# A change to a kernel

A Trainium2 kernel in raw Bass for eight cores. Each change is traced through the code before it is run; then its result is given, and at the end why.

## The inputs

From the reference program:

~~~python
D_MODEL = 1024
BATCH = 8
SEQ = 2048
DEPTH = 2
DEC_BATCH = 128
DEC_SEQ = 1
PAST_LEN = 16384
PAGE_SIZE = 128
N_MIXERS = 2
N_CONV_LAYERS = (DEPTH + 1) // 2
N_GMLP_LAYERS = DEPTH // 2
CONV_WIDTH = 31
CONV_CTX = CONV_WIDTH - 1
GMLP_CHUNK = 128
GMLP_WIDTH = 2 * D_MODEL
GMLP_GROUPS = 8
GMLP_GROUP_DIM = GMLP_WIDTH // GMLP_GROUPS
D_FF = -(-8 * D_MODEL // (3 * 256)) * 256
EPS = 1e-6
kernel_name = "hybrid_conformer_conv_chunk_gmlp_adaln_step"
def setup_inputs(seed: int = 0) -> dict:
    key = jax.random.key(seed)
    ks = iter(jax.random.split(key, 40))
    f32 = jnp.float32
    nrm = lambda shape, s: jax.random.normal(next(ks), shape, f32) * s
    gain = lambda shape: 1.0 + nrm(shape, 0.02)
    D, E, F, C, G = D_MODEL, GMLP_WIDTH, D_FF, GMLP_CHUNK, GMLP_GROUPS
    NA, NB = N_CONV_LAYERS, N_GMLP_LAYERS
    return {
        "x_prompt": nrm((BATCH, SEQ, D), 1.0),
        "x_sample": nrm((DEC_BATCH, DEC_SEQ, D), 1.0),
        "c_prompt": nrm((BATCH, D), 1.0),
        "c_sample": nrm((DEC_BATCH, D), 1.0),
        "state_conv": nrm((NA, DEC_BATCH, CONV_CTX, D), 0.5),
        "w_ada": nrm((DEPTH, D, 6 * D), 0.5 * D ** -0.5),
        "b_ada": nrm((DEPTH, 6 * D), 0.02),
        "norm_mix_g": gain((DEPTH, D)),
        "norm_ffn_g": gain((DEPTH, D)),
        "final_norm_g": gain((D,)),
        "conv_w_pw1": nrm((NA, D, 2 * D), D ** -0.5),
        "conv_b_pw1": nrm((NA, 2 * D), 0.02),
        "conv_w_dw": nrm((NA, CONV_WIDTH, D), CONV_WIDTH ** -0.5),
        "conv_b_dw": nrm((NA, D), 0.02),
        "conv_ln_g": gain((NA, D)),
        "conv_ln_b": nrm((NA, D), 0.02),
        "conv_w_pw2": nrm((NA, D, D), D ** -0.5),
        "conv_b_pw2": nrm((NA, D), 0.02),
        "gmlp_w_in": nrm((NB, D, 2 * E), D ** -0.5),
        "gmlp_b_in": nrm((NB, 2 * E), 0.02),
        "gmlp_ln_g": gain((NB, E)),
        "gmlp_ln_b": nrm((NB, E), 0.02),
        "gmlp_w_s": nrm((NB, G, C, C), C ** -0.5),
        "gmlp_b_s": gain((NB, G, C)),
        "gmlp_w_out": nrm((NB, E, D), E ** -0.5),
        "gmlp_b_out": nrm((NB, D), 0.02),
        "ffn_w_gate": nrm((DEPTH, D, F), D ** -0.5),
        "ffn_w_up": nrm((DEPTH, D, F), D ** -0.5),
        "ffn_w_down": nrm((DEPTH, F, D), F ** -0.5),
    }
~~~

## The kernel

This version passes the check below. Parts that the changes do not touch are left out, as marked.

~~~python
import contextlib
import numpy as np
import concourse.bass as bass
import concourse.mybir as mybir
from concourse.bass_utils import run_bass_kernel_spmd
F32 = mybir.dt.float32
BF16 = mybir.dt.bfloat16
I32 = mybir.dt.int32
AF = mybir.ActivationFunctionType
ALU = mybir.AluOpType
AX = mybir.AxisListType
NCORES = 8
D = 1024
KC = 8
SEQ = 2048
NT = 512
NTI = 4
NS = 16
E = 2048
EC = 16
# ... lines 21 to 27 left out
UNIT_CHUNKS = (4, 4, 4, 2, 4, 4)
NU = len(UNIT_CHUNKS)
# ... lines 30 to 34 left out
_o = 0
for _n, _w in PP_LAYOUT:
# ... lines 37 to 42 stand in the diff
        self.n = 0
        self.known = known
        self.seen = {}
    def did(self, *key):
        self.n += 1
        self.seen[key] = self.n
        return self.sem, 1
# ... lines 50 to 55 left out
    def at(self, *key):
        assert not self.known or key in self.known, key
        return self.sem, self.known.get(key, 1)
# ... lines 59 to 62 left out
        self.engine = engine
        self.past = {}
    def wait_ge(self, sem, value):
        if self.past.get(sem.name, 0) < value:
            self.past[sem.name] = value
            self.engine.wait_ge(sem, value)
# ... lines 69 to 78 stand in the diff
    p = [('ada', 0, j, h) for j in (1, 0) for h in (0, 1)] + [('pw1', h) for h in range(4)]
# ... lines 80 to 101 left out
    def step(self, n=1):
        for _ in range(n):
            while self.q:
                if next(self.q[0][1], self) is self:
                    self.q.pop(0)
                    continue
                break
    def finish(self, tag):
        while any(t == tag for t, _ in self.q):
            for _ in self.q[0][1]:
                pass
            self.q.pop(0)
def stages():
    out = []
    emit = out.append
    bank_n = [0, 0]
    kept = set()
    bg = Background()
    def bank():
        while True:
            b = bank_n[0] % 8
            bank_n[0] += 1
            if b not in kept:
                return b
# ... lines 126 to 138 left out
    def steps(g, n):
        for _ in range(n):
            next(g, None)
# ... lines 142 to 171 left out
    def sample_norm(nid):
        emit(('snsq', nid))
        yield
        yield
        emit(('sn', nid, bank()))
        yield
    def ada(l, j, h, b=None):
# ... lines 179 to 237 stand in the diff
            for k in ('d',) if lastu else ('g', 'u', 'd'):
                free((k, l, u))
        if last is not None and l == 0:
            last(NTI - 1)
# ... lines 242 to 315 left out
    for _ in n0:
# ... lines 317 to 327 left out
    sg = conv_sample()
# ... lines 329 to 332 left out
    c0 = dw_half(0)
# ... lines 334 to 353 left out
    for _ in c0:
# ... lines 355 to 365 left out
    for _ in ln0:
# ... lines 367 to 371 left out
    steps(c1, 2)
    emit(('csp',))
    e0, e1 = e_tile(0), e_tile(1)
    for k in range(5):
        steps(e0, 2 if k < 3 else 1)
# ... lines 377 to 382 stand in the diff
        steps(c1, 1)
        steps(f0, 3)
    for _ in c1:
        pass
    for _ in f0:
        pass
    ln1 = ln_half(1)
    steps(ln1, 1)
# ... lines 391 to 411 stand in the diff
    bg.add(('f', 3), norm(('f', 3)))
    for h in range(2):
        free(('pw2', h))
    def before(u):
        if 1 <= u <= 3:
            emit(('gset', u - 1, bank(), bank()) if u == 3 else ('gset', u - 1))
# ... lines 418 to 424 stand in the diff
        bank_n[1] += 1
# ... lines 426 to 461 left out
    for _ in sample_norm('g'):
# ... lines 463 to 491 left out
    ffn_phase(1, last=last1)
# ... lines 493 to 496 left out
def lay_program(known):
# ... lines 498 to 537 left out
    XS = sb("XS", [128, KC, NS])[:, :, :]
    PP = sb("PP", [128, NPP])
    ONES = sb("ONESB", [128, 128], BF16)[:, :]
# ... lines 541 to 545 left out
    ST2 = sb("ST2", [128, 3 * NS])
# ... lines 547 to 551 left out
    PS = nc.alloc_psum_tensor("PS", [128, 8, 512], F32)
    made = {}
    def at(name, kb, shape, dt=F32):
        lo = int(kb * 1024)
        size = int(np.prod(shape[1:])) * (4 if dt == F32 else 2)
        assert lo % 32 == 0 and lo + size <= TEMP, (name, kb)
        if (name, lo) not in made:
            v = nc.alloc_sbuf_tensor_at("%s_%d" % (name, len(made)), list(shape), dt, offset=WORK + lo)
            made[name, lo] = v[tuple(slice(None) for _ in shape)]
        return made[name, lo]
# ... lines 562 to 577 left out
    W = {}
    SLOT_OF = {}
    for st in ORDER:
# ... lines 581 to 592 left out
    def xc(t, c):
        return X[:, c, t * NT:(t + 1) * NT]
    def x3(t, a=0, b=KC):
        return X[:, a:b, t * NT:(t + 1) * NT]
    def modcol(j, c):
        return MOD[:, j, c, 0:1]
    def mods(j):
        return MOD[:, j, :, 1:1 + NS]
# ... lines 601 to 607 left out
    SG = at("SG", 16, [128, NT])
# ... lines 609 to 619 left out
    HBS = at("HBS", 19.5, [128, KC, NS], BF16)
    BBS = at("BBS", 19.75, [128, KC, NS], BF16)
    BBR = [at("BBR", kb, [128, 4, KC, 256], BF16) for kb in (28.5, 45.5)]
    BBC = [[at("BBC", kb + 8 * k, [128, 4, 4, 256], BF16) for k in range(2)] for kb in (0, 28.5)]
    LN = [[at("LN", kb, [128, 256]) for kb in kbs] for kbs in ((78.25, 79.25, 80.25), (82.5, 83.5, 78.5))]
    TT = [at("TT", 78.5 + 2 * i, [128, NT]) for i in range(2)]
# ... lines 626 to 642 stand in the diff
    MX = [at("MX", 79.5 + 2 * i, [128, NT]) for i in range(2)]
    FRS = at("fRS", 53.5, [128, NT])
    FSQ = at("fSQ", 57.5, [128, KC, NT], BF16)
# ... lines 646 to 667 stand in the diff
    names += ['x%d' % i for i in range(5)]
# ... lines 669 to 673 left out
    C = {n: Count((known or {}).get(n, {})) for n in names}
    PE, ACT, DVE, POOL = C['pe_done'], C['act_done'], C['dve_done'], C['pool_done']
# ... lines 676 to 678 left out
    def x_there(nid, c):
        l, t = nid
        if l == 'c':
            return C['x%d' % (c // 4)].at() if t == 0 else C['x%d' % (t + 1)].at()
# ... lines 683 to 689 stand in the diff
        def fill(b, who):
            for w in empty.get(b, ()):
                pe.wait_ge(*w)
            empty[b] = who
        def group(out, pairs, start=True, stop=True):
            n = len(pairs)
            for i, (a, m) in enumerate(pairs):
                ins = pe.engine.matmul(out, lhsT=a, rhs=m, start=(start and i == 0), stop=(stop and i == n - 1))
            return ins
        for st in ORDER:
# ... lines 700 to 779 left out
            elif k in ('sln', 'svn'):
                _, b1, b2 = st
# ... lines 782 to 788 left out
            elif k == 'se':
# ... lines 790 to 794 left out
                for m in range(KC):
                    w, o = W['pw2', m // 4], m % 4 * 128
# ... lines 797 to 852 stand in the diff
                    fill(b, [DVE.at('r', hb)])
                    pe.wait_ge(*DVE.at('wt'))
                    for gg in range(4):
                        ins = group(PS[:, b, gg * 128:(gg + 1) * 128], [(ONES, WT[:, hb * 4 + gg, :])])
                    ins.then_inc(*PE.did('r', hb))
            elif k == 'v':
                _, t, q, b0 = st
                H = norm_out(('g', t))
# ... lines 861 to 864 left out
                for nb in range(4):
                    cols = slice(nb * 512, (nb + 1) * 512)
# ... lines 867 to 928 left out
            elif k == 'ldn':
                _, h, m0, banks, hid = st
                n = UNIT_CHUNKS[-1]
                cols = slice(h * 256, h * 256 + 256)
                pe.wait_ge(*weights(('d', 1, NU - 1)))
# ... lines 934 to 940 stand in the diff
                _, h, b = st
                fill(b, [ACT.at('lln', h)])
                pe.wait_ge(*ACT.at('lsq', h, 4))
                group(PS[:, b, 0:256], [(ONES, FSH[:, h, c, :]) for c in range(KC)]).then_inc(*PE.did('lsum', h))
    def scalar(act):
# ... lines 946 to 950 left out
        for st in ORDER:
            k = st[0]
            if k == 'start':
                act.wait_ge(*C['cin'].at())
                a.activation(out=CS, in_=CIN, func=AF.Silu).then_inc(*ACT.did('cs'))
            elif k == 'nsq':
                _, nid, c = st
# ... lines 958 to 974 stand in the diff
                    act.wait_ge(*DVE.at('vn', 3, 3))
                elif nid in (('h', 2), ('h', 3)):
                    act.wait_ge(*PE.at('um', 3, EC - 1))
                H = norm_out(nid)
                a.activation(out=H[:, c:c + 4, :], in_=x3(nid[1], c, c + 4), func=AF.Square).then_inc(*ACT.did('nsq', nid, c))
            elif k == 'nrs':
                nid = st[1]
                act.wait_ge(*PE.at('nsum', nid))
# ... lines 983 to 989 stand in the diff
                    act.wait_ge(*PE.at('st', 1, 15))
                elif nid[0] == 'f' and nid[1] > 1:
                    act.wait_ge(*DVE.at('nst', ('f', nid[1] - 1), KC - 1))
                root(norm_rs(nid), PS[:, st_bank[nid], :], ('nln', nid), 1.0 / D).then_inc(*ACT.did('nrs', nid))
            elif k == 'nfin':
# ... lines 995 to 998 left out
                ho, hi = norm_out(nid)[:, c, :], norm_tm(nid, c)
                if n['chunks']:
                    ho = ho.rearrange("p (n q s) -> p q n s", n=4, q=4)
                    hi = hi.rearrange("p (q n s) -> p q n s", n=4, q=4)
                a.activation(out=ho, in_=hi, func=AF.Identity,
# ... lines 1004 to 1013 stand in the diff
                act.wait_ge(*PE.at('sn', s))
# ... lines 1015 to 1019 left out
            elif k == 'z':
                _, t, j, bg, bv = st
# ... lines 1022 to 1077 left out
            elif k == 'sln':
                act.wait_ge(*DVE.at('sln', 'sums'))
                root(ST2[:, NS:2 * NS], ST2[:, 2 * NS:3 * NS], ('sln', 'ln'), 1.0).then_inc(*ACT.did('sln', 'rs'))
                act.wait_ge(*DVE.at('sln'))
# ... lines 1082 to 1113 stand in the diff
                    act.wait_ge(*PE.at('v', t, q, 2 * hf_ + 1))
# ... lines 1115 to 1121 stand in the diff
            elif k == 'sv':
                for c in range(EC):
                    act.wait_ge(*PE.at('sv', c))
# ... lines 1125 to 1131 stand in the diff
                root(ST2[:, 2 * NS:3 * NS], ST2[:, NS:2 * NS], ('svn', 'ln'), 1.0).then_inc(*ACT.did('svn', 'rs'))
            elif k == 'um':
                _, t, c, b1, b, i = st
# ... lines 1135 to 1139 left out
            elif k == 'su':
# ... lines 1141 to 1143 left out
                for m in range(4):
                    ins = a.activation(out=UF[i][:, m * NS:(m + 1) * NS], in_=PS[:, b, m * NS:(m + 1) * NS],
                                       func=AF.Gelu_apprx_tanh, bias=ppc('binu', 4 * h + m))
                ins.then_inc(*ACT.did('su', h))
            elif k == 'o':
                _, t, m, b = st
                act.wait_ge(*PE.at('o', t, m))
                act.wait_ge(*(DVE.at('o', t, m - 2) if m > 1 else DVE.at('um', t, EC - 1)))
                act.wait_ge(*DVE.at('der', 1, 1))
                a.activation(out=MX[m % 2], in_=PS[:, b, :], func=AF.Identity, bias=dercol(1, m),
# ... lines 1154 to 1160 stand in the diff
                a.activation(out=FSQ[:, c:c + 4, :], in_=x3(t, c, c + 4), func=AF.Square).then_inc(*ACT.did('fsq', t, c))
            elif k == 'frs':
                t = st[1]
                act.wait_ge(*PE.at('fsum', t))
# ... lines 1165 to 1171 stand in the diff
                act.wait_ge(*PE.at('sfin'))
                act.wait_ge(*DVE.at('fout', 0, KC - 1))
                root(FRS[:, 0:NS], PS[:, st[1], 0:NS], ('sfln',), 1.0 / D).then_inc(*ACT.did('sfrs'))
            elif k == 'ldn':
                _, h, m0, banks, hid = st
# ... lines 1177 to 1185 left out
    def vector(dve):
        v = dve.engine
        def tt(out, in0, in1, op):
            return v.tensor_tensor(out=out, in0=in0, in1=in1, op=op)
# ... lines 1190 to 1193 left out
        def stt(out, in0, s, in1, op0, op1):
            return v.scalar_tensor_tensor(out=out, in0=in0, scalar=s, in1=in1, op0=op0, op1=op1)
        def step(ins, *key):
            ins.then_inc(*DVE.did(*key))
            dve.wait_ge(*DVE.at(*key))
# ... lines 1199 to 1202 left out
        for st in ORDER:
# ... lines 1204 to 1226 left out
            elif k == 'nst':
# ... lines 1228 to 1234 left out
                if c >= lag:
                    dve.wait_ge(*ACT.at('nfin', nid, c - lag))
                stt(norm_tm(nid, c), xc(nid[1], c), dercol(dj, c), norm_rs(nid), ALU.mult, ALU.mult).then_inc(*DVE.did('nst', nid, c))
            elif k == 'sn':
                s = st[1]
                H, rs, t3, dj, jsh = SNORM[s]
# ... lines 1241 to 1247 stand in the diff
                step(tt(t3, t3, ders(dj), ALU.mult), 'sn2', s)
                tt(H, t3, mods(jsh), ALU.add).then_inc(*DVE.did('sn', s))
            elif k == 'z':
                _, t, j, bg, bv = st
# ... lines 1252 to 1260 left out
                sg, pv = (a.rearrange("p (q s) -> p q s", q=4) for a in (SG, PS[:, bv, :]))
# ... lines 1262 to 1349 left out
            elif k == 'se':
                b = st[1]
                dve.wait_ge(*PE.at('se'))
                dve.wait_ge(*ACT.at('nfin', ('c', 3), KC - 1))
                dve.wait_ge(*DVE.at('der', 0, 1))
                step(tt(TTS, PS[:, b, 0:KC * NS].rearrange("p (c n) -> p c n", c=KC), mods(2), ALU.mult), 'se', 'read')
# ... lines 1356 to 1403 stand in the diff
                    dve.wait_ge(*C['tril'].at())
                    tt(WT, WT, TRILB.unsqueeze(1).broadcast_to([128, 8, 128]), ALU.mult).then_inc(*DVE.did('wt'))
# ... lines 1406 to 1409 left out
                else:
                    dve.wait_ge(*C['bs'].at())
                    for hb in range(2):
                        dve.wait_ge(*PE.at('r', hb))
                        for gg in range(4):
                            g = hb * 4 + gg
                            for c in (2 * g + 1, 2 * g):
                                ins = stt(R[:, c, :], PS[:, st[2 + hb], gg * 128:(gg + 1) * 128], ppc('glnb', c), R[:, 2 * g, :],
                                          ALU.mult, ALU.add)
                        ins.then_inc(*DVE.did('r', hb))
# ... lines 1420 to 1427 stand in the diff
                        ins = v.bn_stats(out=s[:, 6 * i:6 * i + 6], in_=V[:, i * 512:(i + 1) * 512])
                        ins.then_inc(*DVE.did('bn', t, q, i))
# ... lines 1430 to 1435 left out
                step(ts(hv, var, -0.5, ALU.mult), 'vs4', t, q)
# ... lines 1437 to 1450 stand in the diff
                dve.wait_ge(*PE.at('um', t, c))
                dve.wait_ge(*DVE.at('r', 1))
                mx = MX[i]
                if mx_user[t, c] is not None:
                    dve.wait_ge(*DVE.at(*mx_user[t, c]))
                stt(mx.rearrange("p (q t) -> p q t", q=4), PS[:, b, :].rearrange("p (q t) -> p q t", q=4), ppc('glng', c),
# ... lines 1457 to 1463 stand in the diff
                dve.wait_ge(*ACT.at('su', h))
                dve.wait_ge(*DVE.at('svm'))
                tt(UMS[:, 4 * h:4 * h + 4, :], UF[i][:, 0:4 * NS].rearrange("p (m n) -> p m n", m=4),
                   VF[:, 4 * h:4 * h + 4, :], ALU.mult).then_inc(*DVE.did('su', h))
# ... lines 1468 to 1472 left out
            elif k == 'so':
# ... lines 1474 to 1476 left out
                t3 = UF[i % 2][:, 0:2 * NS].rearrange("p (m n) -> p m n", m=2)
                step(tt(t3, PS[:, b, 0:2 * NS].rearrange("p (m n) -> p m n", m=2), mods(2)[:, 2 * i:2 * i + 2, :], ALU.mult),
                     'so', i, 'read')
                step(tt(t3, t3, ders(1)[:, 2 * i:2 * i + 2, :], ALU.add), 'so', i, 1)
                tt(XS[:, 2 * i:2 * i + 2, :], XS[:, 2 * i:2 * i + 2, :], t3, ALU.add).then_inc(*DVE.did('so', i))
# ... lines 1482 to 1488 stand in the diff
                for c in range(KC):
                    ins = stt(XS[:, c, :], XS[:, c, :], ppc('fng', c), FRS[:, 0:NS], ALU.mult, ALU.mult)
                ins.then_inc(*DVE.did('sfin'))
            elif k == 'ldn':
                _, h, m0, banks, hid = st
                for mi in range(4):
# ... lines 1495 to 1501 stand in the diff
                dve.wait_ge(*ACT.at('lrs', h))
                for c in range(KC):
                    x = xc(NTI - 1, c)[:, h * 256:h * 256 + 256]
                    dve.wait_ge(*DVE.at('ldn', h, c))
                    stt(x, x, ppc('fng', c), FRH[:, h, :], ALU.mult, ALU.mult).then_inc(*DVE.did('lout', h, c))
    def gpsimd(pool):
# ... lines 1508 to 1514 left out
        for st in ORDER:
# ... lines 1516 to 1545 left out
            elif k == 'staps':
                pool.wait_ge(*C['ctx'].at())
                pool.wait_ge(*C['pp'].at())
# ... lines 1549 to 1555 stand in the diff
                pool.wait_ge(*ACT.at('nfin', ('f', 3), KC - 1))
# ... lines 1557 to 1563 left out
    def sync(sp):
        s = sp.engine
        for st in ORDER:
# ... lines 1567 to 1613 left out
            elif k == 'csp':
                sp.wait_ge(*DVE.at('zl', KC - 1))
                s.dma_start(out=csp_d[:, :, :], in_=ZL[:, :, :]).then_inc(*C['csp'].landed())
            elif k == 'cssc':
# ... lines 1618 to 1625 stand in the diff
                    s.dma_start(out=R.rearrange("p (g two) t -> p g two t", two=2)[:, :, 0, :],
                                in_=rw_d[:, 3 * E:3 * E + D].rearrange("p (g t) -> p g t", g=8)).then_inc(*C['bs'].landed())
            elif k == 'load' and st[1][0] in ('wu', 'wo') and st[1][1] == 0:
# ... lines 1629 to 1657 left out
    uf_user, mx_user, hid_user = {}, {}, {}
    held = {}
    for st in ORDER:
# ... lines 1661 to 1702 left out
def kernel(x_prompt, x_sample, c_prompt, c_sample, state_conv, w_ada, b_ada, norm_mix_g, norm_ffn_g,
# ... lines 1704 to 1753 left out
        cols = slice(f0 * 128, (f0 + n) * 128)
        for nm, w in (('w_gate', ffn_w_gate), ('w_up', ffn_w_up)):
# ... lines 1756 to 1762 left out
        xs = np.ascontiguousarray(x_sample[i * NS:(i + 1) * NS, 0].reshape(NS, KC, 128).transpose(2, 1, 0))
# ... lines 1764 to 1774 left out
    R = res.results
# ... lines 1776 to 1787 left out
~~~

## The check

Each version is built for the chip and then run in the instruction-level simulator with its race detector on. The run must end, and the outputs must be finite and agree with the reference within bounds. A version can fail by a data race, a semaphore race, a deadlock, NaN or inf, wrong values, a read of memory that it has not written, or a refusal by the build. The simulator fills memory that was never written with NaN and refuses most reads of bytes that still belong to an earlier tile.

## Change 1, to the kernel above

~~~diff
--- before.py
+++ after.py
@@ -37,6 +37,12 @@
     PP_OFF[_n] = (_o, _w)
     _o += _w
 NPP = _o
+NX = NS
+SUBS = ((0, 0, 248, NX), (0, 248, 264, 0), (1, 0, NT, 0), (2, 0, NT, 0), (3, 0, NT, 0))
+NSUB = len(SUBS)
+LASTSUB = (1, 2, 3, 4)
+def width(sub):
+    return SUBS[sub][2] + SUBS[sub][3]
 class Count:
     def __init__(self, known):
         self.sem = None
@@ -69,10 +75,10 @@
 NORMS = {}
 for _t in range(NTI):
     NORMS['c', _t] = dict(l=0, half=1, dst=8 * (_t % 2), rs=78.25, tm=(80.25, 82.25), chunks=False)
-    NORMS['f', _t] = dict(l=0, half=2, dst=(16, 0, 8, 24)[_t], rs=(24, 74.5, 74.5, 74.5)[_t],
-                          tm=((26, 30), (76.5, 80.5), (76.5, 82.5), (76.5, 82.5))[_t], chunks=False)
+    NORMS['f', _t] = dict(l=0, half=2, dst=(16, 0, 8, 24.25)[_t], rs=(24.5, 74.5, 74.5, 74.5)[_t],
+                          tm=((26.5, 30.5), (76.5, 80.5), (76.5, 82.5), (76.5, 82.5))[_t], chunks=False)
     NORMS['g', _t] = dict(l=1, half=1, dst=33.5 if _t % 2 == 0 else 0, rs=71.5, tm=(73.5,), chunks=True)
-    NORMS['h', _t] = dict(l=1, half=2, dst=(8, 33.5, 16, 24)[_t], rs=71.5, tm=(73.5,), chunks=False)
+    NORMS['h', _t] = dict(l=1, half=2, dst=(8, 33.5, 16.25, 24.25)[_t], rs=71.5, tm=(73.5,), chunks=False)
 def weight_plan():
     def unit(l, u):
         return [('g', l, u), ('u', l, u), ('d', l, u)]
@@ -179,59 +185,48 @@
         emit(('ada', l, j, h, bank() if b is None else b))
         free(('ada', l, j, h))
         emit(('adat', l, j, h))
-    def ffn_tile(l, u, t, hid, place, tick, mid=None, last=False):
+    def ffn_tile(l, u, sub, hid, place, tick):
         n = UNIT_CHUNKS[u]
         for hc in range(n):
-            emit(('gu', l, u, t, hc, bank(), bank(), hid, place))
+            emit(('gu', l, u, sub, hc, bank(), bank(), hid, place))
             tick()
-        if u == NU - 1 and t == NTI - 1:
+        if u == NU - 1 and sub == NSUB - 1:
             free(('g', l, u))
             free(('u', l, u))
-        if mid is not None:
-            mid(0)
-        if last:
-            bg.finish(('fin', NTI - 2))
-            emit(('lstart',))
-            for h, m0 in ((0, 0), (0, 4), (1, 0)):
-                emit(('ldn', h, m0, [bank() for _ in range(4)], hid))
-            emit(('lsum', 0, bank()))
-            emit(('ldn', 1, 4, [bank() for _ in range(4)], hid))
-            emit(('lrs', 0))
-            emit(('lout', 0))
-            emit(('lsum', 1, bank()))
-            emit(('lrs', 1))
-            emit(('lout', 1))
-            return
+            if l == 1:
+                bg.finish(('fin', NTI - 2))
+                emit(('lstart',))
+                for h, m0 in ((0, 0), (0, 4), (1, 0)):
+                    emit(('ldn', h, m0, [bank() for _ in range(4)], hid))
+                emit(('lsum', 0, bank()))
+                emit(('ldn', 1, 4, [bank() for _ in range(4)], hid))
+                emit(('lrs', 0))
+                emit(('lout', 0))
+                emit(('lsum', 1, bank()))
+                emit(('lrs', 1))
+                emit(('lout', 1))
+                return
         for m0 in (0, 4):
             banks = [bank() for _ in range(4)]
-            emit(('dn', l, u, t, m0, banks, hid))
+            emit(('dn', l, u, sub, m0, banks, hid))
             for mi in range(4):
-                emit(('dnx', l, u, t, m0 + mi, banks[mi], hid))
+                emit(('dnx', l, u, sub, m0 + mi, banks[mi], hid))
                 if mi % 2 == 1:
                     tick()
-        if mid is not None:
-            mid(1)
-    def ffn_sample(l, u, part):
-        if part == 0:
-            emit(('fsgu', l, u, bank(), bank()))
-        else:
-            emit(('fsdn', l, u, bank()))
     def ffn_phase(l, before=None, halves=(), last=None, done=()):
         it = 0
         for u in range(NU):
             if before is not None:
                 before(u)
             lastu = u == NU - 1
-            for t in range(NTI):
-                if u == 0 and t not in done:
+            for sub in range(NSUB):
+                t = SUBS[sub][0]
+                if u == 0 and sub not in done:
                     bg.finish(('f' if l == 0 else 'h', t))
-                if lastu and t > 0 and last is not None:
+                if lastu and sub > 1 and last is not None:
                     last(t - 1)
-                if u > 0 or t not in done:
-                    s = 2 if u == 0 and done else 1
-                    ffn_tile(l, u, t, it % 2, 1, lambda: bg.step(2),
-                             (lambda part, u=u: ffn_sample(l, u, part)) if t == s else None,
-                             lastu and l == 1 and t == NTI - 1)
+                if u > 0 or sub not in done:
+                    ffn_tile(l, u, sub, it % 2, 1, lambda: bg.step(1 if sub < 2 else 2))
                 it += 1
                 if t in (1, 2) and 2 * u + t - 1 < len(halves):
                     ada(*halves[2 * u + t - 1])
@@ -377,6 +372,9 @@
         steps(c1, 1)
         if k == 2:
             emit(('se', bank()))
+        if k == 3:
+            for _ in sample_norm('f'):
+                pass
     f0 = norm(('f', 0))
     for k in range(5):
         steps(e1, 2 if k < 3 else 1)
@@ -391,21 +389,22 @@
     f1 = norm(('f', 1))
     ticks = [0]
     def tick():
-        steps(ln1, 1)
-        if ticks[0] >= 3:
+        if ticks[0] % 2 == 0:
+            steps(ln1, 1)
+        elif ticks[0] >= 6:
             steps(f1, 2)
         ticks[0] += 1
     ffn_tile(0, 0, 0, 0, 0, tick)
+    ffn_tile(0, 0, 1, 1, 0, tick)
     for _ in ln1:
         pass
     finish_half(1)
     emit(('cssc',))
     for _ in f1:
         pass
-    ffn_tile(0, 0, 1, 1, 0, lambda: None)
-    sn = sample_norm('f')
+    ffn_tile(0, 0, 2, 0, 0, lambda: None)
     for _ in e_tile(2):
-        steps(sn, 1)
+        pass
     bg.add(('f', 2), norm(('f', 2)))
     for _ in e_tile(3):
         bg.step(2)
@@ -418,7 +417,7 @@
     def last0(t):
         if t in (0, 1):
             bg.add(('g', t), norm(('g', t)))
-    ffn_phase(0, before, [(1, j, h) for j in range(5) for h in (0, 1)], last0, (0, 1))
+    ffn_phase(0, before, [(1, j, h) for j in range(5) for h in (0, 1)], last0, (0, 1, 2))
     bg.finish(('g', 0))
     def bank4():
         g = bank_n[1] % 2
@@ -626,17 +625,16 @@
     TTS = at("TTS", 82.5, [128, KC, NS])
     HID = [[at("HID", kb, [128, 4, NT], BF16) for kb in kbs] for kbs in ((62.5, 66.5), (41.5, 45.5))]
     SGT = [[at("SGT", kb, [128, NT]) for kb in kbs] for kbs in ((70.5, 72.5), (49.5, 51.5))]
-    SGS = at("SGS", 32.5, [128, KC * NS])
-    HIDS = at("HIDS", 33, [128, 4 * NS], BF16)
+    SGS = [at("SGS", kb, [128, KC, NS]) for kb in (61.5, 32.5)]
     R = at("R", 57.5, [128, EC, 128])
     ROW = R[0:2, :, :].rearrange("p c t -> p (c t)")
     WT = at("WT", 65.5, [128, 8, 128], BF16)
     BVHL = at("BVHL", 67.5, [128, E], BF16)
     TRILB = at("TRILB", 75.5, [128, 128], BF16)
     V = at("V", 8, [128, E])
-    VNB = at("VNB", 16, [128, 4, E], BF16)
-    UMS = at("UMS", 32.25, [128, EC, NS], BF16)
-    VBS = at("VBS", 32.75, [128, EC, NS], BF16)
+    VNB = at("VNB", 16.25, [128, 4, E], BF16)
+    UMS = at("UMS", 32.5, [128, EC, NS], BF16)
+    VBS = at("VBS", 84.25, [128, EC, NS], BF16)
     STT = [at("ST", 33.25 + 0.125 * i, [128, 32]) for i in range(2)]
     UM = at("UM", 41.5, [128, EC, NT], BF16)
     UF = [at("Uf", 75.5 + 2 * i, [128, NT]) for i in range(2)]
@@ -646,22 +644,29 @@
     FRH = at("fRH", 53.5, [128, 2, NT // 2])
     FSH = at("fSH", 57.5, [128, 2, KC, NT // 2], BF16)
     def norm_out(nid):
+        if nid in (('f', 0), ('h', 0)):
+            return hf0(nid[0])[:, :, NX:NX + NT]
         return at("H" + nid[0], NORMS[nid]['dst'], [128, KC, NT], BF16)
+    def hf0(half):
+        return at("H" + half, NORMS[half, 0]['dst'], [128, KC, NX + NT], BF16)
     def norm_rs(nid):
         return at("RS" + nid[0], NORMS[nid]['rs'], [128, NT])
     def norm_tm(nid, c):
         tm = NORMS[nid]['tm']
         return at("TM" + nid[0], tm[c % len(tm)], [128, NT])
     SNORM = {'c': (HBS, ST2[:, 0:NS], SA[:, 0:KC, :], 0, 0),
-             'f': (at("HFS", 84.5, [128, KC, NS], BF16), ST2[:, 0:NS], at("T3S", 61.5, [128, KC, NS]), 2, 3),
-             'g': (at("HS", 32, [128, KC, NS], BF16), norm_rs(('g', 0))[:, 0:NS],
+             'f': (hf0('f')[:, :, 0:NS], ST2[:, 0:NS], at("T3S", 83, [128, KC, NS]), 2, 3),
+             'g': (at("HS", 32.25, [128, KC, NS], BF16), norm_rs(('g', 0))[:, 0:NS],
                    norm_tm(('g', 0), 0)[:, 0:KC * NS].rearrange("p (c n) -> p c n", c=KC), 0, 0),
-             'h': (at("HFS1", 32, [128, KC, NS], BF16), norm_rs(('g', 0))[:, 0:NS],
+             'h': (hf0('h')[:, :, 0:NS], norm_rs(('g', 0))[:, 0:NS],
                    norm_tm(('g', 0), 0)[:, 0:KC * NS].rearrange("p (c n) -> p c n", c=KC), 2, 3)}
-    HFS = [SNORM['f'][0], SNORM['h'][0]]
     HS = SNORM['g'][0]
-    def hf(l, t):
-        return norm_out(('f' if l == 0 else 'h', t))
+    def hf(l, sub):
+        t, c0, n, ns = SUBS[sub]
+        half = 'f' if l == 0 else 'h'
+        if t:
+            return norm_out((half, t))
+        return hf0(half)[:, :, NX + c0 - ns:NX + c0 + n]
     names = ['pe_done', 'act_done', 'dve_done', 'pool_done']
     names += ['slot%d' % k for k in range(NSLOT)]
     names += ['cin', 'pp', 'xs', 'wk', 'de', 'oq', 'ctx', 'zs', 'csp', 'cssc', 'wst', 'tril', 'bv', 'row', 'bs', 'gv', 'ys']
@@ -683,7 +688,7 @@
         if l == 'f':
             return DVE.at('e', t, c)
         if l == 'g':
-            return DVE.at('dnx', 0, NU - 1, t, c)
+            return DVE.at('dnx', 0, NU - 1, LASTSUB[t], c)
         return DVE.at('o', t, c)
     def tensor(pe):
         empty = {}
@@ -797,56 +802,38 @@
                     ins = group(PS[:, b, m * NS:(m + 1) * NS], [(w[:, kc, o:o + 128], BBS[:, kc, :]) for kc in range(KC)])
                 ins.then_inc(*PE.did('se'))
             elif k == 'gu':
-                _, l, u, t, hc, b1, b2, hid, place = st
-                H = hf(l, t)
+                _, l, u, sub, hc, b1, b2, hid, place = st
+                H, n = hf(l, sub), width(sub)
                 wg, wu = W['g', l, u], W['u', l, u]
                 cols = slice(hc * 128, (hc + 1) * 128)
+                half = 'f' if l == 0 else 'h'
                 pe.wait_ge(*weights(('g', l, u)))
-                fill(b1, [ACT.at('sg', l, u, t, hc)])
-                pe.wait_ge(*ACT.at('nfin', ('f' if l == 0 else 'h', t), KC - 1))
-                group(PS[:, b1, :], [(wg[:, kc, cols], H[:, kc, :]) for kc in range(KC)]).then_inc(*PE.did('g', l, u, t, hc))
+                fill(b1, [ACT.at('sg', l, u, sub, hc)])
+                pe.wait_ge(*ACT.at('nfin', (half, SUBS[sub][0]), KC - 1))
+                if SUBS[sub][3]:
+                    pe.wait_ge(*DVE.at('sn', half))
+                group(PS[:, b1, 0:n], [(wg[:, kc, cols], H[:, kc, :]) for kc in range(KC)]).then_inc(*PE.did('g', l, u, sub, hc))
                 pe.wait_ge(*weights(('u', l, u)))
-                fill(b2, [DVE.at('hid', l, u, t, hc)])
-                group(PS[:, b2, :], [(wu[:, kc, cols], H[:, kc, :]) for kc in range(KC)]).then_inc(*PE.did('u', l, u, t, hc))
+                fill(b2, [DVE.at('hid', l, u, sub, hc)])
+                group(PS[:, b2, 0:n], [(wu[:, kc, cols], H[:, kc, :]) for kc in range(KC)]).then_inc(*PE.did('u', l, u, sub, hc))
             elif k == 'dn':
-                _, l, u, t, m0, banks, hid = st
-                n = UNIT_CHUNKS[u]
-                wd, hd = W['d', l, u], HID[0 if (l, u) == (0, 0) and t < 2 else 1][hid]
+                _, l, u, sub, m0, banks, hid = st
+                n, w = UNIT_CHUNKS[u], width(sub)
+                wd, hd = W['d', l, u], HID[0 if (l, u) == (0, 0) and sub < 3 else 1][hid]
                 pe.wait_ge(*weights(('d', l, u)))
                 for mi in range(4):
                     m = m0 + mi
-                    fill(banks[mi], [DVE.at('dnx', l, u, t, m)])
-                    pe.wait_ge(*DVE.at('hid', l, u, t, n - 2))
-                    group(PS[:, banks[mi], :], [(wd[:, hc, m * 128:(m + 1) * 128], hd[:, hc, :]) for hc in range(n - 1)],
+                    fill(banks[mi], [DVE.at('dnx', l, u, sub, m)])
+                    pe.wait_ge(*DVE.at('hid', l, u, sub, n - 2))
+                    group(PS[:, banks[mi], 0:w], [(wd[:, hc, m * 128:(m + 1) * 128], hd[:, hc, 0:w]) for hc in range(n - 1)],
                           stop=False)
             elif k == 'dnx':
-                _, l, u, t, m, b, hid = st
-                n = UNIT_CHUNKS[u]
-                wd, hd = W['d', l, u], HID[0 if (l, u) == (0, 0) and t < 2 else 1][hid]
-                pe.wait_ge(*DVE.at('hid', l, u, t, n - 1))
-                group(PS[:, b, :], [(wd[:, n - 1, m * 128:(m + 1) * 128], hd[:, n - 1, :])],
-                      start=False).then_inc(*PE.did('dnx', l, u, t, m))
-            elif k == 'fsgu':
-                _, l, u, b1, b2 = st
-                n = UNIT_CHUNKS[u]
-                pe.wait_ge(*DVE.at('sn', 'f' if l == 0 else 'h'))
-                for nm, b, who in (('g', b1, ACT.at('fsg', l, u)), ('u', b2, DVE.at('fsh', l, u))):
-                    w = W[nm, l, u]
-                    fill(b, [who])
-                    for hc in range(n):
-                        ins = group(PS[:, b, hc * NS:(hc + 1) * NS],
-                                    [(w[:, kc, hc * 128:(hc + 1) * 128], HFS[l][:, kc, :]) for kc in range(KC)])
-                    ins.then_inc(*PE.did('fs' + nm, l, u))
-            elif k == 'fsdn':
-                _, l, u, b = st
-                n = UNIT_CHUNKS[u]
-                fill(b, [DVE.at('fsd', l, u)])
-                pe.wait_ge(*DVE.at('fsh', l, u))
-                for m in range(KC):
-                    ins = group(PS[:, b, m * NS:(m + 1) * NS],
-                                [(W['d', l, u][:, hc, m * 128:(m + 1) * 128], HIDS[:, hc * NS:(hc + 1) * NS])
-                                 for hc in range(n)])
-                ins.then_inc(*PE.did('fsd', l, u))
+                _, l, u, sub, m, b, hid = st
+                n, w = UNIT_CHUNKS[u], width(sub)
+                wd, hd = W['d', l, u], HID[0 if (l, u) == (0, 0) and sub < 3 else 1][hid]
+                pe.wait_ge(*DVE.at('hid', l, u, sub, n - 1))
+                group(PS[:, b, 0:w], [(wd[:, n - 1, m * 128:(m + 1) * 128], hd[:, n - 1, 0:w])],
+                      start=False).then_inc(*PE.did('dnx', l, u, sub, m))
             elif k == 'gset' and st[1] == 2:
                 for hb in range(2):
                     b = st[2 + hb]
@@ -934,7 +921,7 @@
                 for mi in range(4):
                     m = m0 + mi
                     fill(banks[mi], [DVE.at('ldn', h, m)])
-                    pe.wait_ge(*DVE.at('hid', 1, NU - 1, NTI - 1, n - 1))
+                    pe.wait_ge(*DVE.at('hid', 1, NU - 1, NSUB - 1, n - 1))
                     group(PS[:, banks[mi], 0:256], [(W['d', 1, NU - 1][:, hc, m * 128:(m + 1) * 128], HID[1][hid][:, hc, cols])
                                                     for hc in range(n)]).then_inc(*PE.did('ldn', h, m))
             elif k == 'lsum':
@@ -958,17 +945,12 @@
                 act.wait_ge(*x_there(nid, c + 3))
                 if nid[0] == 'c' and nid[1] > 1:
                     act.wait_ge(*PE.at('z', nid[1] - 2, KC - 1))
-                elif nid == ('f', 0):
-                    act.wait_ge(*PE.at('se'))
-                    act.wait_ge(*DVE.at('z', NTI - 1, KC - 1))
-                    act.wait_ge(*C['zout6'].at())
-                    act.wait_ge(*C['zout7'].at())
                 elif nid in (('f', 1), ('f', 2)):
                     act.wait_ge(*PE.at('e', 1, KC - 1))
                 elif nid == ('f', 3):
                     act.wait_ge(*PE.at('e', 3, KC - 1))
                 elif nid == ('g', 1):
-                    act.wait_ge(*PE.at('u', 0, NU - 1, 1, UNIT_CHUNKS[-1] - 1))
+                    act.wait_ge(*PE.at('u', 0, NU - 1, 2, UNIT_CHUNKS[-1] - 1))
                 elif nid in (('g', 2), ('g', 3), ('h', 1)):
                     act.wait_ge(*PE.at('ug', 2 if nid[0] == 'h' else nid[1] - 2, EC - 1))
                 elif nid == ('h', 0):
@@ -983,7 +965,7 @@
                 if nid[1] > 0 and nid[0] != 'f':
                     act.wait_ge(*DVE.at('nst', (nid[0], nid[1] - 1), KC - 1))
                 elif nid[0] == 'g':
-                    act.wait_ge(*DVE.at('hid', 0, 0, 1, 3))
+                    act.wait_ge(*DVE.at('hid', 0, 0, 2, 3))
                 elif nid[0] == 'h':
                     act.wait_ge(*DVE.at('sn', 'h'))
                 elif nid == ('f', 1):
@@ -1004,10 +986,20 @@
                              bias=modcol(0 if n['half'] == 1 else 3, c)).then_inc(*ACT.did('nfin', nid, c))
             elif k == 'snsq':
                 s = st[1]
-                act.wait_ge(*(C['xs'].at() if s == 'c' else DVE.at('se') if s == 'f' else
-                              DVE.at('fsd', 0, NU - 1) if s == 'g' else DVE.at('so', 3)))
-                act.wait_ge(*(ACT.at('cs') if s == 'c' else PE.at('st', 1, 15) if s == 'f' else
-                              PE.at('e', 3, KC - 1) if s == 'g' else PE.at('su', 3)))
+                if s == 'c':
+                    act.wait_ge(*C['xs'].at())
+                elif s == 'f':
+                    act.wait_ge(*DVE.at('se'))
+                    act.wait_ge(*PE.at('se'))
+                    act.wait_ge(*DVE.at('z', NTI - 1, KC - 1))
+                    act.wait_ge(*C['zout6'].at())
+                    act.wait_ge(*C['zout7'].at())
+                elif s == 'g':
+                    act.wait_ge(*DVE.at('xs', 0, NU - 1))
+                    act.wait_ge(*PE.at('u', 0, NU - 1, NSUB - 1, UNIT_CHUNKS[-1] - 1))
+                else:
+                    act.wait_ge(*DVE.at('so', 3))
+                    act.wait_ge(*DVE.at('vn', 3, 3))
                 a.activation(out=SNORM[s][0], in_=XS, func=AF.Square).then_inc(*ACT.did('snsq', s))
             elif k == 'sn':
                 _, s, b = st
@@ -1082,32 +1074,22 @@
                 act.wait_ge(*PE.at('sln'))
                 a.activation(out=BBS, in_=YS, func=AF.Silu).then_inc(*ACT.did('sln', 'silu'))
             elif k == 'gu':
-                _, l, u, t, hc, b1, b2, hid, place = st
-                act.wait_ge(*PE.at('g', l, u, t, hc))
+                _, l, u, sub, hc, b1, b2, hid, place = st
+                n = width(sub)
+                act.wait_ge(*PE.at('g', l, u, sub, hc))
                 if hc > 1:
-                    act.wait_ge(*DVE.at('hid', l, u, t, hc - 2))
-                elif (l, u, t) == (0, 0, 0):
+                    act.wait_ge(*DVE.at('hid', l, u, sub, hc - 2))
+                elif (l, u, sub) == (0, 0, 0):
                     act.wait_ge(*PE.at('st', 1, 15))
-                elif (l, u, t) == (0, 0, 2):
+                elif (l, u, sub) == (0, 0, 3):
                     act.wait_ge(*C['bout2'].at())
                     act.wait_ge(*C['bout3'].at())
-                elif (l, u, t) == (1, 0, 0):
+                elif (l, u, sub) == (1, 0, 0):
                     act.wait_ge(*PE.at('o', 3, KC - 1))
                 else:
-                    pu, pt = (u, t - 1) if t else (u - 1, NTI - 1)
-                    act.wait_ge(*DVE.at('hid', l, pu, pt, UNIT_CHUNKS[pu] - 2 + hc))
-                a.activation(out=SGT[place][hc % 2], in_=PS[:, b1, :], func=AF.Silu).then_inc(*ACT.did('sg', l, u, t, hc))
-            elif k == 'fsgu':
-                _, l, u, b1, b2 = st
-                n = UNIT_CHUNKS[u] * NS
-                act.wait_ge(*PE.at('fsg', l, u))
-                if u:
-                    act.wait_ge(*DVE.at('fsd', l, u - 1))
-                elif l:
-                    act.wait_ge(*PE.at('so', 3))
-                else:
-                    act.wait_ge(*PE.at('e', 3, KC - 1))
-                a.activation(out=SGS[:, 0:n], in_=PS[:, b1, 0:n], func=AF.Silu).then_inc(*ACT.did('fsg', l, u))
+                    pu, ps = (u, sub - 1) if sub else (u - 1, NSUB - 1)
+                    act.wait_ge(*DVE.at('hid', l, pu, ps, UNIT_CHUNKS[pu] - 2 + hc))
+                a.activation(out=SGT[place][hc % 2][:, 0:n], in_=PS[:, b1, 0:n], func=AF.Silu).then_inc(*ACT.did('sg', l, u, sub, hc))
             elif k == 'v':
                 _, t, q, b0 = st
                 for hf_ in range(2):
@@ -1115,7 +1097,7 @@
                     if q or t:
                         act.wait_ge(*DVE.at('vn', *((t, q - 1) if q else (t - 1, 3))))
                     else:
-                        act.wait_ge(*PE.at('u', 0, NU - 1, 2, UNIT_CHUNKS[-1] - 1))
+                        act.wait_ge(*PE.at('u', 0, NU - 1, 3, UNIT_CHUNKS[-1] - 1))
                     b = b0 + 2 * hf_
                     a.activation(out=V[:, hf_ * 1024:(hf_ + 1) * 1024], in_=PS[:, b:b + 2, :].rearrange("p a b -> p (a b)"),
                                  func=AF.Gelu_apprx_tanh).then_inc(*ACT.did('v', t, q, hf_))
@@ -1125,7 +1107,7 @@
                     a.activation(out=VF[:, c, :], in_=PS[:, st[1][c], 0:NS], func=AF.Gelu_apprx_tanh,
                                  bias=ppc('binv', c)).then_inc(*ACT.did('sv', c))
                 act.wait_ge(*ACT.at('sv', EC - 1))
-                act.wait_ge(*DVE.at('fsd', 0, NU - 1))
+                act.wait_ge(*DVE.at('xs', 0, NU - 1))
                 a.activation(out=UMS, in_=VF, func=AF.Square).then_inc(*ACT.did('svn', 'yq'))
             elif k == 'svn':
                 act.wait_ge(*DVE.at('svn', 'sums'))
@@ -1154,7 +1136,7 @@
                              scale=modcol(2, m)).then_inc(*ACT.did('o', t, m))
             elif k == 'fsq':
                 _, t, c = st
-                act.wait_ge(*DVE.at('dnx', 1, NU - 1, t, c + 3))
+                act.wait_ge(*DVE.at('dnx', 1, NU - 1, LASTSUB[t], c + 3))
                 act.wait_ge(*(PE.at('fsum', t - 1) if t else DVE.at('mx', 3, EC - 1)))
                 if t == 2:
                     act.wait_ge(*PE.at('sfin'))
@@ -1165,7 +1147,7 @@
                 act.wait_ge(*(DVE.at('fout', t - 1, KC - 1) if t else PE.at('o', 3, KC - 1)))
                 root(FRS, PS[:, fs_bank[t], :], ('fln', t), 1.0 / D).then_inc(*ACT.did('frs', t))
             elif k == 'sfsq':
-                act.wait_ge(*DVE.at('fsd', 1, NU - 1))
+                act.wait_ge(*DVE.at('xs', 1, NU - 1))
                 act.wait_ge(*PE.at('fsum', 0))
                 a.activation(out=FSQ[:, :, 0:NS], in_=XS, func=AF.Square).then_inc(*ACT.did('sfsq'))
             elif k == 'sfin':
@@ -1241,7 +1223,7 @@
                 l = 0 if s in ('c', 'f') else 1
                 dve.wait_ge(*ACT.at('snrs', s))
                 if s == 'f':
-                    dve.wait_ge(*C['bout3'].at())
+                    dve.wait_ge(*ACT.at('nfin', ('c', 3), KC - 1))
                 dve.wait_ge(*DVE.at('der', l, dj))
                 dve.wait_ge(*DVE.at('mod', l, jsh, 1))
                 step(tt(t3, XS, deep(rs, KC), ALU.mult), 'sn1', s)
@@ -1356,48 +1338,43 @@
                 step(tt(TTS, TTS, ders(1), ALU.add), 'se', 1)
                 tt(XS, XS, TTS, ALU.add).then_inc(*DVE.did('se'))
             elif k == 'gu':
-                _, l, u, t, hc, b1, b2, hid, place = st
-                dve.wait_ge(*ACT.at('sg', l, u, t, hc))
-                dve.wait_ge(*PE.at('u', l, u, t, hc))
+                _, l, u, sub, hc, b1, b2, hid, place = st
+                n = width(sub)
+                dve.wait_ge(*ACT.at('sg', l, u, sub, hc))
+                dve.wait_ge(*PE.at('u', l, u, sub, hc))
                 if hc == 0:
-                    if hid_user[l, u, t] is not None:
-                        dve.wait_ge(*PE.at(*hid_user[l, u, t]))
-                    elif (l, u, t) == (0, 0, 2):
+                    if hid_user[l, u, sub] is not None:
+                        dve.wait_ge(*PE.at(*hid_user[l, u, sub]))
+                    elif (l, u, sub) == (0, 0, 3):
                         dve.wait_ge(*C['bout2'].at())
                         dve.wait_ge(*C['bout3'].at())
-                tt(HID[place][hid][:, hc, :], SGT[place][hc % 2], PS[:, b2, :], ALU.mult).then_inc(*DVE.did('hid', l, u, t, hc))
+                tt(HID[place][hid][:, hc, 0:n], SGT[place][hc % 2][:, 0:n], PS[:, b2, 0:n], ALU.mult).then_inc(*DVE.did('hid', l, u, sub, hc))
             elif k == 'dnx':
-                _, l, u, t, m, b, hid = st
-                dve.wait_ge(*PE.at('dnx', l, u, t, m))
+                _, l, u, sub, m, b, hid = st
+                t, c0, n, ns = SUBS[sub]
+                dve.wait_ge(*PE.at('dnx', l, u, sub, m))
                 dve.wait_ge(*DVE.at('mod', l, 5, 1))
-                dve.wait_ge(*(DVE.at('dnx', l, u - 1, t, m) if u else DVE.at('e' if l == 0 else 'o', t, m)))
+                dve.wait_ge(*(DVE.at('dnx', l, u - 1, sub, m) if u else DVE.at('e' if l == 0 else 'o', t, m)))
                 if u == 0:
                     dve.wait_ge(*ACT.at('nsq', ('f' if l == 0 else 'h', t), 4))
-                stt(xc(t, m), PS[:, b, :], modcol(5, m), xc(t, m), ALU.mult, ALU.add).then_inc(*DVE.did('dnx', l, u, t, m))
-            elif k == 'fsgu':
-                _, l, u, b1, b2 = st
-                n = UNIT_CHUNKS[u] * NS
-                dve.wait_ge(*ACT.at('fsg', l, u))
-                dve.wait_ge(*PE.at('fsu', l, u))
-                if u:
-                    dve.wait_ge(*PE.at('fsd', l, u - 1))
-                elif l:
-                    dve.wait_ge(*PE.at('svn'))
-                tt(HIDS[:, 0:n], SGS[:, 0:n], PS[:, b2, 0:n], ALU.mult).then_inc(*DVE.did('fsh', l, u))
-            elif k == 'fsdn':
-                _, l, u, b = st
-                dve.wait_ge(*PE.at('fsd', l, u))
-                dve.wait_ge(*DVE.at('fsh', l, u))
-                dve.wait_ge(*DVE.at('mod', l, 5, 1))
-                t3 = SGS[:, :].rearrange("p (c n) -> p c n", c=KC)
-                step(tt(t3, PS[:, b, 0:KC * NS].rearrange("p (c n) -> p c n", c=KC), mods(5), ALU.mult), 'fsd1', l, u)
-                if u == 0:
-                    dve.wait_ge(*ACT.at('snsq', 'f' if l == 0 else 'h'))
-                tt(XS, XS, t3, ALU.add).then_inc(*DVE.did('fsd', l, u))
-                dve.wait_ge(*DVE.at('fsd', l, u))
+                x, gs = xc(t, m)[:, c0:c0 + n], SGS[0 if (l, u) == (0, 0) else 1]
+                ins = stt(x, PS[:, b, ns:ns + n], modcol(5, m), x, ALU.mult, ALU.add)
+                if ns:
+                    ins.then_inc(*DVE.did('dnp', l, u, sub, m))
+                    if m == 0 and u:
+                        dve.wait_ge(*DVE.at('xs', l, u - 1))
+                    elif m == 0 and l:
+                        dve.wait_ge(*PE.at('so', 3))
+                    ins = tt(gs[:, m, :], PS[:, b, 0:NS], mods(5)[:, m, :], ALU.mult)
+                ins.then_inc(*DVE.did('dnx', l, u, sub, m))
+                if ns and m == KC - 1:
+                    dve.wait_ge(*DVE.at('dnx', l, u, sub, m))
+                    if u == 0:
+                        dve.wait_ge(*ACT.at('snsq', 'f' if l == 0 else 'h'))
+                    tt(XS, XS, gs, ALU.add).then_inc(*DVE.did('xs', l, u))
             elif k == 'gset':
                 if st[1] == 0:
-                    dve.wait_ge(*PE.at('dnx', 0, 0, 1, KC - 1))
+                    dve.wait_ge(*PE.at('dnx', 0, 0, 2, KC - 1))
                     v.memset(BVHL, 0.0).then_inc(*DVE.did('bv0'))
                 elif st[1] == 1:
                     dve.wait_ge(*C['wst'].at())
@@ -1420,8 +1397,6 @@
             elif k == 'v':
                 _, t, q, b0 = st
                 s = STT[q % 2]
-                if (t, q) == (0, 0):
-                    dve.wait_ge(*PE.at('fsd', 0, NU - 1))
                 for hf_ in range(2):
                     dve.wait_ge(*ACT.at('v', t, q, hf_))
                     for i in (2 * hf_, 2 * hf_ + 1):
@@ -1437,14 +1412,13 @@
                 for i in range(3):
                     step(stt(tmp, y, hv, y, ALU.mult, ALU.mult), 'vn1', t, q, i)
                     step(stt(y, tmp, 1.5, y, ALU.add, ALU.mult), 'vn2', t, q, i)
-                dve.wait_ge(*(PE.at('um', t - 1, EC - 1) if t else PE.at('u', 0, NU - 1, 3, UNIT_CHUNKS[-1] - 1)))
+                dve.wait_ge(*(PE.at('um', t - 1, EC - 1) if t else PE.at('u', 0, NU - 1, NSUB - 1, UNIT_CHUNKS[-1] - 1)))
                 for hf_ in range(2):
                     cols = slice(hf_ * 1024, (hf_ + 1) * 1024)
                     ins = ts(VNB[:, q, cols], V[:, cols], s[:, 24:25], ALU.subtract, y, ALU.mult)
                     ins.then_inc(*DVE.did('vn' if hf_ else 'vnh', t, q))
             elif k == 'sv':
                 dve.wait_ge(*ACT.at('sv', EC - 1))
-                dve.wait_ge(*PE.at('fsd', 0, NU - 1))
                 v.tensor_copy(out=VBS, in_=VF).then_inc(*DVE.did('svn', 'yb'))
             elif k == 'um':
                 _, t, c, b1, b, i = st
@@ -1457,7 +1431,7 @@
                     R[:, c, :].unsqueeze(1).broadcast_to([128, 4, 128]), ALU.mult, ALU.add).then_inc(*DVE.did('mx', t, c))
                 dve.wait_ge(*DVE.at('mx', t, c))
                 dve.wait_ge(*ACT.at('um', t, c))
-                dve.wait_ge(*(PE.at('o', t - 1, KC - 1) if t else PE.at('dnx', 0, NU - 1, 3, KC - 1)))
+                dve.wait_ge(*(PE.at('o', t - 1, KC - 1) if t else PE.at('dnx', 0, NU - 1, NSUB - 1, KC - 1)))
                 tt(UM[:, c, :], UF[i], mx, ALU.mult).then_inc(*DVE.did('um', t, c))
             elif k == 'su':
                 _, h, b, i = st
@@ -1482,7 +1456,7 @@
             elif k == 'fout':
                 _, t, c = st
                 dve.wait_ge(*ACT.at('frs', t))
-                dve.wait_ge(*DVE.at('dnx', 1, NU - 1, t, c))
+                dve.wait_ge(*DVE.at('dnx', 1, NU - 1, LASTSUB[t], c))
                 stt(xc(t, c), xc(t, c), ppc('fng', c), FRS, ALU.mult, ALU.mult).then_inc(*DVE.did('fout', t, c))
             elif k == 'sfin':
                 dve.wait_ge(*ACT.at('sfrs'))
@@ -1495,7 +1469,7 @@
                     m = m0 + mi
                     x = xc(NTI - 1, m)[:, h * 256:h * 256 + 256]
                     dve.wait_ge(*PE.at('ldn', h, m))
-                    dve.wait_ge(*DVE.at('dnx', 1, NU - 2, NTI - 1, m))
+                    dve.wait_ge(*DVE.at('dnx', 1, NU - 2, NSUB - 1, m))
                     stt(x, PS[:, banks[mi], 0:256], modcol(5, m), x, ALU.mult, ALU.add).then_inc(*DVE.did('ldn', h, m))
             elif k == 'lout':
                 h = st[1]
@@ -1549,7 +1523,7 @@
                 g.tensor_tensor(out=CTXF, in0=CTXF, in1=WDW[:, :, 0:CTX].unsqueeze(2).broadcast_to([128, KC, NS, CTX]),
                                 op=ALU.mult).then_inc(*POOL.did('staps'))
             elif k == 'gset' and st[1] == 0:
-                pool.wait_ge(*PE.at('dnx', 0, 0, 1, KC - 1))
+                pool.wait_ge(*PE.at('dnx', 0, 0, 2, KC - 1))
                 turn()
                 g.dma_start(out=WT, in_=wsT_d[:, :, :]).then_inc(*C['wst'].landed())
                 begun(C['wst'])
@@ -1618,8 +1592,8 @@
                 s.dma_start(out=cssc_d[:, :, :], in_=sc_d[:, 1:CTX, :]).then_inc(*C['cssc'].landed())
             elif k == 'gset' and st[1] < 2:
                 if st[1] == 0:
-                    sp.wait_ge(*PE.at('dnx', 0, 0, 1, KC - 1))
-                    sp.wait_ge(*DVE.at('sn', 'f'))
+                    sp.wait_ge(*PE.at('dnx', 0, 0, 2, KC - 1))
+                    sp.wait_ge(*DVE.at('xs', 0, 0))
                     s.dma_start(out=ROW, in_=rw_d[0:2, 0:E]).then_inc(*C['row'].landed())
                 else:
                     sp.wait_ge(*DVE.at('bv'))
~~~

### Trace

1. Hunks in order.
- Adds `NX`, `SUBS`, `LASTSUB`, `width`; tile 0 becomes 248 tokens plus 16 samples, then 264 tokens.
- `NORMS`: f0, f3, h2, h3 and f0's `rs`/`tm` move by 0.25 or 0.5 KiB.
- `ffn_tile`/`ffn_phase` run over subs; `fsgu`/`fsdn` go.
- `sample_norm('f')` moves to `k == 3` of the e0 loop; ticks are halved and `done` is (0, 1, 2).
- Layout: `SGS` twice, `HIDS`/`HFS` gone, `VNB`, `UMS`, `VBS`, `HS`, `T3S` moved, `hf0` added.
- Tensor, scalar, vector, gpsimd and sync streams: keys change from t to sub, waits on `fsd` become `xs`, some waits go.

2. Shapes. `hf0` is 8*528*2 = 8448 bytes, 8.25 KiB. Sub 0 gives columns 16+0-16 = 0 to 264; sub 1 gives 264 to 528; subs 2 to 4 take `norm_out`. `norm_out(('f', 0))` is columns 16:528, so norm and samples are disjoint. The PSUM output is 264 fp32, within one bank. In `dnx`, tokens are `PS[:, b, 16:264]` and samples `0:16`; sub 1 has ns = 0 and reads `0:264` into tokens 248 to 512. The counts agree.

3. Bytes, by KiB. f0 16–24.25, f3 24.25–32.25, f0 RS 24.5–26.5, TM 26.5–28.5 and 30.5–32.5. h0 8–16.25, h2 16.25–24.25, h3 24.25–32.25, VNB 16.25–32.25, HS 32.25–32.5, UMS and SGS[1] 32.5–33, STT 33.25–33.5, then H at 33.5. VBS ends at 84.75, where the old HFS (84.5 plus 0.25) also ended. f0's TM lies inside BBR[0] as before, in the same first 4 KiB block. No new pair overlaps by accident among the printed buffers.

4. Is early `snsq f` safe? It writes columns 0:16 of all eight chunks over 16–24.25, where SG (16) and BBS (19.75) lived. It waits `PE.at('se')` for BBS, `DVE.at('z', NTI - 1, KC - 1)` for SG, and zout6 and zout7. The same four waits left `nsq` of f0. That norm is created after the first e0 loop, so ACT passes the `snsq` waits first, which closes the removal. Could ACT block forever? `se` is emitted at k = 2, and `csp`, which waits `zl` at KC-1, is emitted before the loop. The emission of z and zout is left out, but nothing printed places it later.

5. T3S is now 83–83.5, inside the c norm's TM at 82.25–84.25 and LN[1][0] at 82.5–83.5. The first is closed by `dve.wait_ge(*ACT.at('nfin', ('c', 3), KC - 1))`. TTS ends at 83, so it does not overlap. LN[1] comes with ln1, created after f0's norm is run out. ACT has then waited on f0's `nst`, which follows `sn` on DVE's single counter. The LN writer's lines are left out.

6. The folded sample path. At (0,0) sub 0, m = 0, DVE writes SGS[0][:,0]; m = 7 completes `dnx`, then DVE waits it and `snsq f`, and adds into XS. At u = 1, m = 0 waits `xs` of u = 0 before SGS[1]. At u = 5 it waits u = 4. At l = 1, u = 0 it waits `PE.at('so', 3)`, the last reader of UMS, and `snsq h`, which waited `so` 3. The bank is released by `dnx`, whose increment is on the sample `tt`, after the token read. One PSUM input in each instruction, fp32 output to SBUF: legal.

7. Sample operand for PE: `gu` waits `DVE.at('sn', half)` where ns is nonzero, and `nfin`. For h0, `snsq h` waits `vn 3 3`, the last reader of V at 8–16. V's first write waits `u` at sub 3 (f2 at 8). g1 waits sub 2 (f1 at 0). VNB waits sub 4, covering f0 and f3. HS waits the same last `u`. `svn yq` into UMS waits `xs 0 5`, the last SGS[1] reader. The removed `fsd` waits guarded HIDS and SGS at STT and VBS addresses that nothing printed shares now; f3's TM, which reaches 84.5, is past because VBS follows ACT `sv`.

8. HID and SGT. Place 0 uses hids 0, 1, 0 for subs 0, 1, 2. In the phase, `it` skips to 3, so sub 3 takes hid 1, sub 4 hid 0, and u = 1 sub 0 hid 1: alternating. ACT's SGT reuse for hc 0 and 1 waits the previous sub's last two `hid`; with a 2-chunk unit these are 0 and 1. Sub 3 waits bout2 and bout3. `hid_user` is filled in left-out lines. `dn` reads place 0 for `sub < 3`, which agrees.

9. Sub 1 now runs while ln1 is stepping. Ticks: 8 per sub, 16 in all; ln1 gets 8 steps, f1 gets 2 at ticks 7, 9, 11, 13, 15, ten. Before, 8 and ten, with f1 also starting after four ln1 steps. The interleaving of ln1 and f1 is kept. HID[0][1] (66.5–70.5) and SGS[0] (61.5–62) are written earlier than those bytes were. `sg` of (0,0,0) waits `PE.at('st', 1, 15)`; what else lies there is left out.

10. Does the row load lose a wait? ROW covers R, 57.5–65.5, so it overlaps BBR[1] at 45.5–61.5, read by a bout DMA. Formerly SP waited `sn f`, and that waited bout3. Now `sn f` does not, and `xs 0 0` and `dnx 0 0 2` both precede sub 3, where bout3 is waited. So the two printed waits do not imply bout3. However, `gset 0` is emitted at u = 1, after e tiles 2 and 3 and after `free` of unit 0's weights. A weight load refilling those slots must wait for PE's last use in sub 4, which follows `hid` of sub 3 and so bout3; a load of BBC[1] would wait bout as well. Whether SP issues either stands in left-out lines. It stays a possible race, open but not shown.

11. Tail. `x_there` and `fsq` use `LASTSUB`, so g0 waits sub 1, which follows sub 0 on DVE. `last(t - 1)` fires at subs 2, 3, 4 with 0, 1, 2, after both pieces of tile 0. `sfsq` waits `xs 1 5`, produced in sub 0. `ldn` uses `hid` and `dnx` of sub 4. Renamed keys all have producers in the printed code.

12. Weighing: nothing printed fails with certainty. The riskiest access is the ROW load over BBR[1], followed by SGS[0] during ln1. SGS[0] is itself closed against ROW by `sp.wait_ge(*DVE.at('xs', 0, 0))`. A pass is forecast; the alternative is a data race at ROW.

Verdict before the run: it passes the check (chance of passing: 64 in 100).

### Result

The version passed the check. It also gave the right result on a Trainium2 chip.

## Why change 1 passed

A near version failed with a data race:

~~~text
RaceCondition: Single-core race (core 0)
WRITE(BBC_25_170) without proper synchronization with prior op READ(SGS_44_189) which is DVE instruction #329, but this WRITE is only synchronized with DVE instructions through #324. The current op is SDMA packets on HWDGE queue of SP (qSPDynamicHW) engines 0,1,2,3,4,5,6,7,8,9,10,11,12,13,14,15 (#31 on engine 0).
Prior Instruction I-14229 : DVE TensorTensor out=[dt.float32@XS_set:[[128, 128], [1, 128]]] in=[dt.float32@XS_set:[[128, 128], [1, 128]], dt.float32@SGS_44_189_set:[[128, 128], [1, 128]]] op=AluOpType.add  update:S[dve_done]++1
[cut]
~~~

From that version to this one:

~~~diff
--- before.py
+++ after.py
@@ -626,5 +626,5 @@
     HID = [[at("HID", kb, [128, 4, NT], BF16) for kb in kbs] for kbs in ((62.5, 66.5), (41.5, 45.5))]
     SGT = [[at("SGT", kb, [128, NT]) for kb in kbs] for kbs in ((70.5, 72.5), (49.5, 51.5))]
-    SGS = at("SGS", 32.5, [128, KC, NS])
+    SGS = [at("SGS", kb, [128, KC, NS]) for kb in (61.5, 32.5)]
     R = at("R", 57.5, [128, EC, 128])
     ROW = R[0:2, :, :].rearrange("p c t -> p (c t)")
@@ -1358,5 +1358,5 @@
                 if u == 0:
                     dve.wait_ge(*ACT.at('nsq', ('f' if l == 0 else 'h', t), 4))
-                x = xc(t, m)[:, c0:c0 + n]
+                x, gs = xc(t, m)[:, c0:c0 + n], SGS[0 if (l, u) == (0, 0) else 1]
                 ins = stt(x, PS[:, b, ns:ns + n], modcol(5, m), x, ALU.mult, ALU.add)
                 if ns:
@@ -1366,7 +1366,5 @@
                     elif m == 0 and l:
                         dve.wait_ge(*PE.at('so', 3))
-                    elif m == 0:
-                        dve.wait_ge(*ACT.at('nfin', ('f', 0), KC - 1))
-                    ins = tt(SGS[:, m, :], PS[:, b, 0:NS], mods(5)[:, m, :], ALU.mult)
+                    ins = tt(gs[:, m, :], PS[:, b, 0:NS], mods(5)[:, m, :], ALU.mult)
                 ins.then_inc(*DVE.did('dnx', l, u, sub, m))
                 if ns and m == KC - 1:
@@ -1374,5 +1372,5 @@
                     if u == 0:
                         dve.wait_ge(*ACT.at('snsq', 'f' if l == 0 else 'h'))
-                    tt(XS, XS, SGS, ALU.add).then_inc(*DVE.did('xs', l, u))
+                    tt(XS, XS, gs, ALU.add).then_inc(*DVE.did('xs', l, u))
             elif k == 'gset':
                 if st[1] == 0:
@@ -1596,5 +1594,5 @@
                 if st[1] == 0:
                     sp.wait_ge(*PE.at('dnx', 0, 0, 2, KC - 1))
-                    sp.wait_ge(*DVE.at('sn', 'f'))
+                    sp.wait_ge(*DVE.at('xs', 0, 0))
                     s.dma_start(out=ROW, in_=rw_d[0:2, 0:E]).then_inc(*C['row'].landed())
                 else:
~~~

The easiest place to break is the staging buffer for the samples' down-projection. It is now written inside unit 0's sub 0, before `e_tile(2)` and `e_tile(3)` are emitted. The near version kept it at 32.5 to 33 KiB. `BBC` holds 8 KiB per piece, so the piece at 28.5 covers 28.5 to 36.5 and contains those bytes.

The message names the pair: I-14229, the DVE add of `XS` and `SGS`, reads (#329), while an SP-queue DMA writes `BBC`, ordered only behind DVE #324. That the overlapped piece is the one at 28.5 follows from the printed offsets.

`SGS = [at("SGS", kb, [128, KC, NS]) for kb in (61.5, 32.5)]` with `SGS[0 if (l, u) == (0, 0) else 1]` moves only layer 0's unit 0 use to 61.5 to 62. That lies past `BBR[1]` (45.5 to 61.5) and below `HID` at 62.5, but inside `R`. So the later `ROW` load takes `sp.wait_ge(*DVE.at('xs', 0, 0))`.

From unit 1 on, no race was reported at 32.5; the lines in which the e tiles use `BBC` are left out. Sub 4's matmuls wait f3's `nfin`, and f3's square waits `PE.at('e', 3, KC - 1)`; DVE reaches unit 1 only after sub 4's `dnx`.

The deciding rule, that an SBUF write must be ordered behind an earlier read of the same bytes, comes from the message.

The trace in hindsight. Steps 6 and 12 reached one half: the two `SGS` buffers, and `xs 0 0` against `ROW`. The BBC overlap that moved `SGS[0]` away from 32.5 was never tested.

Step 3 is false twice. "f0's TM lies inside BBR[0]": only 30.5 to 32.5 does; 26.5 to 28.5 ends where `BBR[0]` begins. "No new pair overlaps by accident among the printed buffers": `VBS` at 84.25 to 84.75 newly meets f3's TM at 82.5 to 84.5, which step 7 itself notes and finds ordered, and `HS` at 32.25 to 32.5 newly meets f0's TM at 30.5 to 32.5, which no step notes.

Step 1 is false where it says that f0 moves: its destination stays at 16 and only grows by 0.25 KiB. Step 7 is false where it says that the removed `fsd` waits guarded `HIDS` and `SGS` at `STT`: `HIDS` held 128 bytes, 33 to 33.125 KiB, and `SGS` ended at 33, so neither reached `STT` at 33.25.

Step 10's doubt about `ROW` and `BBR[1]` rested on left-out lines; the simulator's race detector reported no such race here. Steps 4, 5, 8 and 9 also leaned on left-out lines. The chip result adds only that the outputs were right in that run.

To carry over. When a small scratch buffer's first use moves earlier, compare its byte range with every DMA destination that is still being loaded in that phase, and check that the next load over its new address waits for the scratch's last reader.
